# A change to a kernel

A Trainium2 kernel in raw Bass for eight cores. Each change is traced through the code before it is run; then its result is given, and at the end why.

## The inputs

From the reference program:

~~~python
D_MODEL = 1024
BATCH = 8
SEQ = 2048
DEPTH = 1
DEC_BATCH = 128
DEC_SEQ = 1
PAST_LEN = 16384
PAGE_SIZE = 128
D_CONV = D_MODEL
CONV_WIDTH = 31
D_POOL = D_MODEL
POOL_WINDOWS = (2, 4, 8, 16)
POOL_GROUPS = len(POOL_WINDOWS)
POOL_GW = D_POOL // POOL_GROUPS
POOL_MAX = 16
D_FF = ((8 * D_MODEL // 3 + 127) // 128) * 128
N_MOD = 9
D_IN = 2 * D_CONV + D_POOL + 2 * D_MODEL
DN_ALPHA = (2.0 * DEPTH) ** 0.25
DN_BETA = (8.0 * DEPTH) ** -0.25
FFN_RES = 0.5
LN_EPS = 1e-5
kernel_name = "gated_conv_pool_macaron_decoder_step"
def setup_inputs(seed: int = 0) -> dict:
    key = jax.random.key(seed)
    ks = jax.random.split(key, 32)
    f32 = jnp.float32
    def nrm(k, shape, scale):
        return jax.random.normal(k, shape, f32) * scale
    def gain(k, shape):
        return 1.0 + 0.05 * jax.random.normal(k, shape, f32)
    L = DEPTH
    return {
        "x_prompt": nrm(ks[0], (BATCH, SEQ, D_MODEL), 1.0),
        "x_sample": nrm(ks[1], (DEC_BATCH, DEC_SEQ, D_MODEL), 1.0),
        "state_conv": nrm(ks[2], (L, DEC_BATCH, CONV_WIDTH - 1, D_CONV), 0.5),
        "state_pool": nrm(ks[3], (L, DEC_BATCH, POOL_MAX - 1, D_POOL), 1.0),
        "c_prompt": nrm(ks[4], (BATCH, D_MODEL), 1.0),
        "c_sample": nrm(ks[5], (DEC_BATCH, D_MODEL), 1.0),
        "w_ada": nrm(ks[6], (L, D_MODEL, N_MOD * D_MODEL), 0.5 * D_MODEL ** -0.5),
        "b_ada": nrm(ks[7], (L, N_MOD * D_MODEL), 0.01),
        "ffn1_w_in": nrm(ks[8], (L, D_MODEL, 2 * D_FF), D_MODEL ** -0.5),
        "ffn1_w_out": nrm(ks[9], (L, D_FF, D_MODEL), DN_BETA * D_FF ** -0.5),
        "ln1_g": gain(ks[10], (L, D_MODEL)),
        "ln1_b": nrm(ks[11], (L, D_MODEL), 0.02),
        "w_in": nrm(ks[12], (L, D_MODEL, D_IN), D_MODEL ** -0.5),
        "conv_w": nrm(ks[13], (L, CONV_WIDTH, D_CONV), CONV_WIDTH ** -0.5),
        "conv_b": nrm(ks[14], (L, D_CONV), 0.02),
        "conv_ln_g": gain(ks[15], (L, D_CONV)),
        "conv_ln_b": nrm(ks[16], (L, D_CONV), 0.02),
        "w_conv_out": nrm(ks[17], (L, D_CONV, D_MODEL), D_CONV ** -0.5),
        "pool_w": nrm(ks[18], (L, POOL_GROUPS, POOL_GW, POOL_GW), POOL_GW ** -0.5),
        "pool_scale": 1.0 + 0.1 * jax.random.normal(ks[19], (L, D_POOL), f32),
        "w_pool_out": nrm(ks[20], (L, D_POOL, D_MODEL), D_POOL ** -0.5),
        "w_out": nrm(ks[21], (L, D_MODEL, D_MODEL), DN_BETA * D_MODEL ** -0.5),
        "ln2_g": gain(ks[22], (L, D_MODEL)),
        "ln2_b": nrm(ks[23], (L, D_MODEL), 0.02),
        "ffn2_w_in": nrm(ks[24], (L, D_MODEL, 2 * D_FF), D_MODEL ** -0.5),
        "ffn2_w_out": nrm(ks[25], (L, D_FF, D_MODEL), DN_BETA * D_FF ** -0.5),
        "ln3_g": gain(ks[26], (L, D_MODEL)),
        "ln3_b": nrm(ks[27], (L, D_MODEL), 0.02),
    }
~~~

## The kernel

This version passes the check below. Parts that the changes do not touch are left out, as marked.

~~~python
import numpy as np
from contextlib import ExitStack
import concourse.bass as bass
import concourse.mybir as mybir
from concourse.bass_utils import run_bass_kernel_spmd
F32 = mybir.dt.float32
BF16 = mybir.dt.bfloat16
AF = mybir.ActivationFunctionType
ALU = mybir.AluOpType
AX = mybir.AxisListType
D = 1024
KC = 8
DFF = 2816
FC = 22
NP = 1024
SW = 16
# ... lines 17 to 21 left out
SLOT = 4096
NQ = 4
NM = 256
NG = 32
# ... lines 26 to 32 left out
MIXER_RUN = 2048
# ... lines 34 to 39 left out
        self.W = w
        self.NB = nb
        self.tiles = [(c, nb) for c in range(0, w, nb)]
        self.nt = len(self.tiles)
        self.s = w > NP
GA = Grp("a", 1044, 348)
GB = Grp("b", 1024, 512)
# ... lines 47 to 53 left out
    def mark(self, *keys, step=1):
        self.n += step
        for k in keys:
            self.at[k] = self.n
        return self.sem, step
    def wait_ge(self, e, key):
        v = self.known.get(key, 0) if not self.known else self.known[key]
        if self.met.get(id(e), 0) < v:
            self.met[id(e)] = v
            e.wait_ge(self.sem, v)
# ... lines 64 to 66 left out
def emit(tables):
    nc = bass.Bass("TRN2", target_bir_lowering=False)
    def din(name, shape):
        return nc.dram_tensor(name, list(shape), F32, kind="ExternalInput").ap()
    def dout(name, shape):
        return nc.dram_tensor(name, list(shape), F32, kind="ExternalOutput").ap()
    def dscr(name, shape, dt):
        return nc.dram_tensor(name, list(shape), dt, kind="Internal").ap()
# ... lines 75 to 83 left out
    ffn_in_w = [din("ffn1_w_in", [11, 128, SLOT]), din("ffn2_w_in", [11, 128, SLOT])]
    ffn_out_w = [din("ffn1_w_out", [KC, 128, FC * 128]), din("ffn2_w_out", [KC, 128, FC * 128])]
# ... lines 86 to 96 left out
    y_d = {"a": dout("y_a", [KC, 128, NP + SW]), "b": dout("y_b", [KC, 128, NP])}
# ... lines 98 to 108 left out
    with es:
        def sb(name, shape, dt=F32):
            return es.enter_context(nc.sbuf_tensor(name, list(shape), dt))
# ... lines 112 to 124 left out
        h_t = {"a": sb("hA", [128, KC, GA.W], BF16), "b": sb("hB", [128, KC, GB.W], BF16)}
        VB = sb("VB", [128, KC * GA.W])
        VS = sb("VS", [128, NG * (GHAL + NM)], BF16)
        ring = sb("ring", [128, NSLOT, SLOT], BF16)
        scr = [sb("scr0", [128, GA.W]), sb("scr1", [128, GA.W])]
        XS = sb("XS", [128, 3, GA.W])
        mean_sb = sb("mean_sb", [128, GA.W])
        rstd_sb = sb("rstd_sb", [128, GA.W])
        R = sb("R", [128, 22976], BF16)
# ... lines 134 to 136 left out
        gls = sb("gls", [128, KC, SW])
        ups = sb("ups", [128, KC, SW])
        ctx = sb("ctx", [128, KC, SW])
        mpv = sb("mpv", [128, KC, SW])
        csb = sb("csb", [128, KC, SW])
# ... lines 142 to 144 left out
        ps = es.enter_context(nc.psum_tensor("ps", [128, 8, 512], F32))
        def hid(g, j):
            return R[:, j * g.W:(j + 1) * g.W]
# ... lines 148 to 155 left out
        xs_bf = XS[:, :, :].rearrange("p s n -> p (s n)").bitcast(BF16)
        toep = [xs_bf[:, i * 1152:(i + 1) * 1152] for i in range(5)] + [
            poolw[:, :, :, :].rearrange("p a b n -> p (a b n)")[:, 0:1152], cwv[:, :, :].rearrange("p g n -> p (g n)")]
# ... lines 159 to 166 stand in the diff
        hflat = h_t["a"][:, :, :].rearrange("p c n -> p (c n)")
# ... lines 168 to 179 left out
        class Quad:
            def __init__(self, g, hh, tbufs, other, xb, yb, cb):
# ... lines 182 to 185 left out
                H, W = self.H, 2 * self.H
# ... lines 187 to 254 left out
        def paced(st, u):
            if u <= DETOUR:
                return 1 if u < (GB if st == "f2a" else GA).nt else 0
# ... lines 258 to 272 stand in the diff
        signals = {}
        def signal(name):
            if name not in signals:
                signals[name] = Signal(es.enter_context(nc.semaphore(name)), tables.get(name, {}))
            return signals[name]
        P = signal("pe_acc")
        A = signal("act_out")
        V = signal("dve_out")
        def DM(name):
            return signal("d_" + name)
# ... lines 283 to 293 left out
            return sorted(range(5), key=lambda i: max((s - n) % NSLOT for s in ring_slots(i)))
# ... lines 295 to 300 stand in the diff
            return (2 * j + b + 4 * t) % 8
        def load_x(e, t, odd):
            a, z = tile_cols(t)
            for i in range(odd, KC, 2):
                e.dma_start(out=chunk(VB, GA, i)[:, a:z], in_=x_d["a"][i][:, a:z]).then_inc(*DM("s_x%d%d" % (i, t)).mark(0, step=16))
# ... lines 306 to 311 stand in the diff
        class Steps:
            def __init__(self):
                self.gens = []
            def add(self, g):
                self.gens.append(g)
            def step(self, n=1):
                for _ in range(n):
                    while self.gens:
                        try:
                            next(self.gens[0])
                            break
                        except StopIteration:
                            self.gens.pop(0)
            def drain(self):
                while self.gens:
                    self.step()
        def tensor_program(e):
# ... lines 329 to 342 left out
            def ada(i, w=None, direct=None):
                key = ("ada", i)
                if direct is None:
                    wsig(key, 0).wait_ge(e, key)
                    wsig(key, 1).wait_ge(e, key)
                    v = wv(key, KC, 512)
                else:
                    DM("s_a%d" % i).wait_ge(e, key)
                A.wait_ge(e, "cT")
                bk = 6 + i % 2
                take([bk], V, ("mod", i))
                ins = None
                for m in range(4):
                    for k in range(KC):
                        lt = v[:, k] if direct is None else kn(direct[k // 4], 512)[:, k % 4]
                        ins = e.matmul(ps[:, bk, m * 17:(m + 1) * 17], lt[:, m * 128:(m + 1) * 128], cT[:, k, :],
                                       start=(k == 0), stop=(k == KC - 1))
                ins.then_inc(*P.mark(key, ("lo", key), ("hi", key)))
# ... lines 361 to 376 left out
            def early(j, i0, i1):
                key = ("f1a", j // 2)
                v = wv(key, KC, 512)
                for b in range(2):
                    o = b * 256 + (j % 2) * 128
                    if i0 == 0:
                        take_group(b, GA, (A, V)[b], ("keep", j, b))
                    ins = None
                    for k in range(i0, i1):
                        wsig(key, k // 4).wait_ge(e, key)
                        for t in range(GA.nt):
                            hpre_ready(k, t)
                        ins = mmk(bank(b, GA), v[:, k, o:o + 128], hp(k), k, KC)
                    if i1 == KC:
                        ins.then_inc(*P.mark(("early", j, b)))
# ... lines 392 to 395 left out
            def first(j, b, t, k0, k1):
# ... lines 397 to 402 left out
                for k in range(k0, k1):
                    wsig(key, k // 4).wait_ge(e, key)
                    hpre_ready(k, t)
                    ins = mmk([(ps[:, bk, 0:GA.NB], t * GA.NB, GA.NB)], v[:, k, o:o + 128], hp(k), k, KC)
                if k1 == KC:
# ... lines 408 to 414 stand in the diff
                        i = 2 * j + b
# ... lines 416 to 420 left out
                    if j % 2:
                        ins.then_inc(*P.mark(("shift", j // 2), ("lo", key), ("hi", key)))
            def ffn_in(g, st, ln, hook, b0=0):
                hh = h_t[g.name]
                for blk in range(b0, FC // 2):
                    key = (st, blk)
                    v = wv(key, KC, 512)
                    for jj in range(2):
                        j = 2 * blk + jj
                        for b in range(2):
                            take_group(b, g, *((A, ("z", st, j)), (V, ("hid", st, j)))[b])
                            o = b * 256 + jj * 128
                            for k in range(KC):
                                if k % 4 == 0:
                                    wsig(key, k // 4).wait_ge(e, key)
                                if j == 2 * b0 and b == 0:
                                    h_ready(g, ln, k)
                                ins = mmk(bank(b, g), v[:, k, o:o + 128], hh[:, k, :], k, KC)
                                if k == 3 and jj and b:
                                    ins.then_inc(*P.mark(("lo", key)))
                            ins.then_inc(*P.mark(("gu", st, j, b), *([("hi", key)] if jj and b else [])))
                        hook(j)
            def winograd(g, q, st, ln, hook):
# ... lines 444 to 483 left out
                def p6(u):
# ... lines 485 to 608 left out
            def mixer(st, g, ln):
# ... lines 610 to 621 left out
                bg.drain()
# ... lines 623 to 640 left out
                bg.drain()
# ... lines 642 to 646 left out
            def tail(g, st, fin):
                n = TPARTS[2][1]
                c0 = TPARTS[2][0]
# ... lines 650 to 662 left out
                for part, (r0, rn) in enumerate(TPARTS):
                    for oc in range(KC):
                        v = wsl[oc].rearrange("p (k n) -> p k n", n=128)
                        bk = 3 * (oc % 2) + part if part < 2 else TBANK[oc % 3]
                        DM("wt%d" % oc).wait_ge(e, 0)
                        take([bk], V, ("v", st + str(part), oc))
                        for k in range(FC):
                            V.wait_ge(e, ("hid", fin, k))
                            ins = e.matmul(ps[:, bk, 0:rn], v[:, k, :], hid(g, k)[:, r0:r0 + rn],
                                           start=(k == 0), stop=(k == FC - 1))
# ... lines 673 to 680 stand in the diff
                stat(KC - 2)
                stat(KC - 1)
            ada(2)
            for j, b in EPAIRS:
                first(j, b, 0, 0, 4)
            ada(3)
            for j, b in EPAIRS:
                first(j, b, 0, 4, 8)
# ... lines 689 to 700 stand in the diff
                bg.step(paced("f1b", u))
                if u in ADA_F1B:
                    ada(ADA_F1B[u])
            winograd(GB, Q1, "f1b", "0b", hook_f1b)
            bg.drain()
# ... lines 706 to 720 left out
            bg.drain()
# ... lines 722 to 724 left out
            bg.drain()
            tail(GB, "t", "f2b")
        def scalar_program(e):
            bg = Steps()
            def act(out, in_, func, *keys, bias=0.0, scale=1.0):
                e.activation(out=out, in_=in_, func=func, bias=bias, scale=scale).then_inc(*A.mark(*keys))
            def rsqrt(g, name, tiles):
                r0, rn = tiles[0][0], sum(n for _, n in tiles)
# ... lines 733 to 740 left out
            def ln(g, name, bname, mod, tiles, behind, bk=6):
                hh = h_t[g.name]
                r0, rn = tiles[0][0], sum(n for _, n in tiles)
                for sig, key in behind:
                    sig.wait_ge(e, key)
                for i, (c0, n) in enumerate(tiles):
                    P.wait_ge(e, ("st", name, i))
                    act(mean_sb[:, c0:c0 + n], ps[:, bk, 0:n], AF.Copy, ("ms", name, i))
# ... lines 749 to 754 stand in the diff
                yield
                for k in range(KC + 2):
                    c = k - 1
                    if 0 <= c < KC:
                        v = chunk(VB, g, c)[:, r0:r0 + rn]
                        V.wait_ge(e, ("lnv", name, c))
                        act(v, v, AF.Identity, ("lnb", name, c), bias=pv(bname, c))
                        if mod is not None:
                            A.wait_ge(e, ("lnb", name, c))
                            mod_wait(e, (mod, c), (mod + 1, c))
                            act(hh[:, c, 0:NP], v[:, 0:NP], AF.Identity, ("h", name, c), bias=modp(mod, c), scale=modp(mod + 1, c))
                    yield
            def ffn_in(g, st, behind, hook, b0=0):
                for sig, key in behind:
                    sig.wait_ge(e, key)
                for j in range(2 * b0, FC):
                    z = scr[j % 2][:, 0:g.W]
# ... lines 772 to 779 stand in the diff
                log, exp = detour
# ... lines 781 to 819 left out
            def keep(j):
                P.wait_ge(e, ("early", j, 0))
                act(P3(pre[2 * j], GA), pb(0, GA), AF.Copy, ("keep", j, 0))
# ... lines 823 to 828 left out
            def scaled(t, *cs_):
                a, z = tile_cols(t)
                z = min(z, NP)
                for c in cs_:
                    x_ready(e, c, t)
                    mod_wait(e, (1, c))
# ... lines 835 to 845 stand in the diff
                V.wait_ge(e, ("cacc", st))
                act(cms, ps[:, 6, 0:NM], AF.Copy, ("cms", st))
                act(crs, ps[:, 6, 0:NM], AF.Square, ("crs", st))
# ... lines 849 to 859 left out
                for k in range(NG // 2 + 1):
                    u = k - 1
                    if u >= 0:
                        c = u // 2
                        for t in range(2):
                            gi = 2 * u + t
# ... lines 866 to 870 left out
                            act(slst[:, c % 4, gi % 4, :], conv[:, gi, :], AF.Silu, ("cs", st, gi),
                                bias=cpv[:, 2, gi:gi + 1], scale=cpv[:, 1, gi:gi + 1])
# ... lines 873 to 889 left out
            def mixer(st, g, behind, other):
# ... lines 891 to 900 left out
                bg.drain()
                def conv_unit(u):
# ... lines 903 to 914 left out
                    for t in range(2):
                        gi = 2 * u + t
# ... lines 917 to 946 left out
                bg.drain()
# ... lines 948 to 957 left out
            wsig(("ada", 3), 1).wait_ge(e, ("ada", 3))
# ... lines 959 to 962 left out
            keep_first(0)
# ... lines 964 to 976 stand in the diff
                mod_wait(e, (0, c), (1, c))
                act(h_t["b"][:, c, 0:NP], XS[:, c % 2, 0:NP], AF.Identity, ("h", "0b", c), bias=modp(0, c), scale=modp(1, c))
            V.wait_ge(e, ("hid", "f1a", FC - 1))
            for oc in range(KC):
                if oc < 7:
                    square(GA, "o1a", oc)
                if oc == 0:
                    h0b(0)
# ... lines 985 to 991 stand in the diff
                P.wait_ge(e, ("fold", n))
                if n < 8:
                    V.wait_ge(e, ("lnv", "1a", 7))
# ... lines 995 to 997 left out
            V.wait_ge(e, ("hid", "f1b", FC - 1))
# ... lines 999 to 1010 left out
            bg.drain()
            V.wait_ge(e, ("hid", "f2a", FC - 1))
# ... lines 1013 to 1016 left out
            bg.drain()
            V.wait_ge(e, ("hid", "f2b", FC - 1))
            hh = h_t["b"]
            for part, (r0, rn) in enumerate(TPARTS):
                st = "t%d" % part
                for oc in range(KC):
                    v = chunk(VB, GB, oc)[:, r0:r0 + rn]
                    V.wait_ge(e, ("v", st, oc))
                    if part < 2:
                        if oc == 2:
                            V.wait_ge(e, ("ls", st, 1))
                        if oc < 2 and part == 1:
# ... lines 1029 to 1042 stand in the diff
            V.wait_ge(e, "tvar")
            act(rstd_sb[:, c0:c0 + n], rstd_sb[:, c0:c0 + n], AF.Ln, "tln", bias=epsT[:, 1:2])
            A.wait_ge(e, "tln")
            act(rstd_sb[:, c0:c0 + n], rstd_sb[:, c0:c0 + n], AF.Exp, "trstd", scale=-0.5)
            V3 = VB[:, 0:KC * NP].rearrange("p (c n) -> p c n", n=NP)[:, :, c0:c0 + n]
# ... lines 1048 to 1053 stand in the diff
                e.tensor_tensor(out=out, in0=in0, in1=in1, op=op).then_inc(*V.mark(*keys))
            def stt(out, in0, scalar, in1, op0, op1, *keys):
                e.scalar_tensor_tensor(out=out, in0=in0, scalar=scalar, in1=in1, op0=op0, op1=op1).then_inc(*V.mark(*keys))
# ... lines 1057 to 1060 left out
            def cpy(out, in_, *keys):
                e.tensor_copy(out=out, in_=in_).then_inc(*V.mark(*keys))
# ... lines 1063 to 1066 left out
            def ada(i):
                src = ps[:, 6 + i % 2, 0:68].rearrange("p (m t) -> p m t", t=17)
                dst = modT[:, 4 * i:4 * i + 4, :]
                bb = baT[:, 4 * i:4 * i + 4].unsqueeze(2).to_broadcast([128, 4, 17])
                m = i // 2
                DM("s_p").wait_ge(e, 1)
                P.wait_ge(e, ("ada", i))
                if m in (1, 4, 7):
                    stt(dst, src, 1.0, bb, ALU.add, ALU.add, ("mod", i))
                elif m in GATE:
                    V.wait_ge(e, ("ba", m))
                    stt(dst, src, GATE[m], bb, ALU.mult, ALU.add, ("mod", i))
                else:
                    tt(dst, src, bb, ALU.add, ("mod", i))
            def ln(g, name, gname, mod, tiles, st, bk=6, bk2=None):
                hh = h_t[g.name]
                bk2 = bk + 1 if bk2 is None else bk2
                r0, rn = tiles[0][0], sum(n for _, n in tiles)
# ... lines 1085 to 1095 left out
                for k in range(KC + 2):
# ... lines 1097 to 1114 left out
                    yield
            def ffn_in(g, st, hook, b0=0):
                for j in range(2 * b0, FC):
# ... lines 1118 to 1126 stand in the diff
                key = (st, b)
                a11, a12, a21, a22 = wblock(wv(key, KC, 512))
# ... lines 1129 to 1190 left out
            def sums(g, st, name, oc, r0, n):
# ... lines 1192 to 1194 left out
                for i in range(2):
# ... lines 1196 to 1206 left out
                    last = oc == KC - 1
# ... lines 1208 to 1235 left out
            def keep(j):
                P.wait_ge(e, ("early", j, 1))
                cpy(P3(pre[2 * j + 1], GA), pb(1, GA), ("keep", j, 1))
# ... lines 1239 to 1251 left out
            def scaled_samples():
                for c in range(KC):
                    x_ready(e, c, GA.nt - 1)
                    mod_wait(e, (1, c))
# ... lines 1256 to 1270 stand in the diff
                DM("s_w").wait_ge(e, 1)
                if gi >= 7:
                    DM("tw%d" % (gi % 7)).wait_ge(e, gi - 7)
# ... lines 1274 to 1348 left out
            def conv_sums(st, u):
# ... lines 1350 to 1353 left out
                last = u == NG // 2 - 1
# ... lines 1355 to 1412 left out
            def gated(st, g, name):
                for oc in range(KC):
# ... lines 1415 to 1424 left out
                    else:
# ... lines 1426 to 1429 left out
                        if st == "mb" and 3 <= oc <= 6:
                            if oc == 3:
                                P.wait_ge(e, ("ada", 17))
# ... lines 1433 to 1440 left out
            def mixer(st, g, name, xsig):
# ... lines 1442 to 1465 left out
                bg.drain()
# ... lines 1467 to 1484 left out
                bg.drain()
# ... lines 1486 to 1509 left out
            scaled(2, 0, 2, 4, 6)
# ... lines 1511 to 1517 stand in the diff
            A.wait_ge(e, "cT")
            cpy(shb, modT[:, 0:8, :], "shb")
            for c in (0, 2, 3, 5, 7):
                mod_wait(e, (0, c), (1, c))
                x_ready(e, c, 0, 1, 2)
                tsc(h_t["a"][:, c, 0:NP], chunk(VB, GA, c)[:, 0:NP], modp(1, c), modp(0, c), ALU.mult, ALU.add, ("h", "0a", c))
# ... lines 1524 to 1537 stand in the diff
                    build_toep(2 * (j - 6))
                    build_toep(2 * (j - 6) + 1)
                if j >= 15:
# ... lines 1541 to 1547 stand in the diff
                resid(GA, "o1a", "1a", oc, 2, chunk(VB, GA, oc), True)
                if oc in ADA_O1A:
# ... lines 1550 to 1570 left out
            bg.drain()
# ... lines 1572 to 1590 left out
            bg.drain()
# ... lines 1592 to 1605 left out
            bg.drain()
            for part, (r0, rn) in enumerate(TPARTS):
                st = "t%d" % part
                for oc in range(KC):
# ... lines 1610 to 1614 left out
                    resid(GB, st, "3b%d" % part, oc, 8, slots[oc % len(slots)][:, 0:rn], False, r0, rn, ps[:, bk:bk + 1, 0:rn], part < 2)
                    if part == 2 and oc == KC - 1:
# ... lines 1617 to 1627 stand in the diff
            vs = [V3[:, 0:4, :], V3[:, 4:8, :]]
            rs = rstd_sb[:, c0:c0 + n]
# ... lines 1630 to 1643 left out
        def gpsimd_program(e):
# ... lines 1645 to 1649 left out
            def load_half(key, src, n, h):
# ... lines 1651 to 1657 left out
                e.dma_start(out=ring[:, s, a:z], in_=src[:, a:z], max_dma_last_dim=run(key, h)).then_inc(
# ... lines 1659 to 1662 left out
            def load(key, src, n=SLOT):
                reserve(key, n)
                load_half(key, src, n, 0)
                load_half(key, src, n, 1)
            def load_ada(i):
                load(("ada", i), w_ada[i])
            def ffn_in(f, st, hook, b0=0):
                for blk in range(b0, FC // 2):
                    load((st, blk), ffn_in_w[f][blk])
                    hook(2 * blk)
                    hook(2 * blk + 1)
# ... lines 1674 to 1677 left out
            def ada_direct(i):
                for h, home in enumerate(ada_home(i)):
                    e.dma_start(out=home, in_=w_ada[i][:, 2048 * h:2048 * h + 2048], max_dma_last_dim=MIXER_RUN).then_inc(
                        *DM("s_a%d" % i).mark(*([("ada", i)] if h else []), step=16))
            def load_fold(half):
# ... lines 1683 to 1687 left out
                e.dma_start(out=fold_src(half), in_=w_po[half], max_dma_last_dim=8192).then_inc(
                    *DM("s_wp%d" % half).mark(half, step=16))
            def mixer(st):
# ... lines 1691 to 1702 left out
                if st == "ma":
# ... lines 1704 to 1706 left out
                    P.wait_ge(e, ("ada", 11))
# ... lines 1708 to 1710 left out
                    P.wait_ge(e, ("ada", 12))
                    ada_direct(14)
                    P.wait_ge(e, ("ada", 13))
                    ada_direct(15)
                else:
# ... lines 1716 to 1719 left out
                    P.wait_ge(e, ("ada", 16))
# ... lines 1721 to 1730 left out
            load_half(("ada", 3), w_ada[3], SLOT, 1)
            load_half(("f1a", 0), ffn_in_w[0][0], SLOT, 1)
# ... lines 1733 to 1750 stand in the diff
                    load_fold(oc - 3)
            ffn_in(0, "f1b", lambda j: load_ada(ADA_F1B[j]) if j in ADA_F1B else None)
# ... lines 1753 to 1755 left out
            def load_in(st, b):
                load((st, b), ffn_in_w[1][b])
# ... lines 1758 to 1764 stand in the diff
                load_out(oc)
# ... lines 1766 to 1781 left out
        def sync_program(e):
            bg = Steps()
            def ln(g, name, mod, dst, tiles):
                r0, rn = tiles[0][0], sum(n for _, n in tiles)
                for i in range(len(tiles)):
                    yield
                for k in range(KC + 2):
                    c = k - 1
                    if 0 <= c < KC:
                        v = chunk(VB, g, c)[:, r0:r0 + rn]
                        A.wait_ge(e, ("lnb", name, c))
                        if mod is None:
                            nn = min(rn, (NP + SW if g.s else NP) - r0)
                            e.dma_start(out=dst[c][:, r0:r0 + nn], in_=v[:, 0:nn]).then_inc(*DM("yo%d" % c).mark((name, c), step=16))
                        else:
                            if g.s:
                                pass
                            e.dma_start(out=dst[c], in_=v).then_inc(*DM("xo%d" % c).mark((name, c), step=16))
                    yield
            def feed(st, src, name, n, c):
# ... lines 1802 to 1807 left out
                elif st == "ma":
                    P.wait_ge(e, ("ada", 15))
# ... lines 1810 to 1816 left out
                e.dma_start(out=mslot[c % 3] if st == "mb" else XS[:, c % 3, 0:n], in_=src[c]).then_inc(*DM("xi%d" % (c % 3)).mark((st, c), step=16))
            def tload(st, gi):
                if gi >= NG:
                    return
                if gi >= NTOEP:
                    P.wait_ge(e, ("conv", st, (gi - NTOEP) // 2))
                DM("tw%d" % (gi % 7)).wait_ge(e, gi)
                e.dma_start(out=toep[gi % NTOEP], in_=tp_dr[gi]).then_inc(*DM("tl%d" % (gi % NTOEP)).mark((st, gi), step=16))
            def mixer(st, g, prev, x1):
# ... lines 1826 to 1840 left out
                bg.drain()
# ... lines 1842 to 1844 left out
                def siluln(c):
                    d_ = chunk(VS, g, c)[:, 0:NP]
# ... lines 1847 to 1864 left out
            load_x(e, 0, 0)
# ... lines 1866 to 1871 stand in the diff
            for gi in range(NG):
                V.wait_ge(e, ("toep", gi))
                if gi == 1:
                    e.dma_start(out=sx480, in_=sconvT.rearrange("c p n -> p c n")).then_inc(*DM("sx480").mark(0, step=16))
# ... lines 1876 to 1883 stand in the diff
                if c == 1:
                    for gi in range(NG - 7, NG):
                        DM("tw%d" % (gi % 7)).wait_ge(e, gi)
# ... lines 1887 to 1890 left out
            bg.drain()
# ... lines 1892 to 1911 left out
            e.dma_start(out=gls_d[:, :], in_=gls[:, :, :].rearrange("p c s -> p (c s)")).then_inc(*DM("o_s").mark(0, step=16))
# ... lines 1913 to 1918 left out
            bg.drain()
# ... lines 1920 to 1925 left out
            def feed_tail(part, c):
                slots = YSLOTS[part]
                if c >= KC:
                    return
                r0, rn = TPARTS[part]
                if c >= len(slots):
                    V.wait_ge(e, ("v", "t%d" % part, c - len(slots)))
                else:
                    P.wait_ge(e, ("p", "f2b", 19 if part < 2 else 21, 3))
# ... lines 1935 to 1962 stand in the diff
            block.vector(vector_program)
# ... lines 1964 to 1989 left out
def make_in_maps(x_prompt, x_sample, state_conv, state_pool, c_prompt, c_sample,
# ... lines 1991 to 1999 left out
    V = np.zeros((32, 4, NG, ND, 4), np.float32)
# ... lines 2001 to 2022 left out
    sc, sp = f(state_conv)[0], f(state_pool)[0]
# ... lines 2024 to 2042 left out
def kernel(**inputs):
# ... lines 2044 to 2048 left out
    R = res.results
    yp, ys, ncp, npp, ncs, nps = [], [], [], [], [], []
# ... lines 2051 to 2065 left out
    return (c(np.stack(yp, axis=0)), c(np.concatenate(ys, axis=0)), c(np.stack(ncp, axis=0)[None]),
            c(np.stack(npp, axis=0)[None]), c(np.concatenate(ncs, axis=0)[None]), c(np.concatenate(nps, axis=0)[None]))
~~~

## The check

Each version is built for the chip and then run in the instruction-level simulator with its race detector on. The run must end, and the outputs must be finite and agree with the reference within bounds. A version can fail by a data race, a semaphore race, a deadlock, NaN or inf, wrong values, a read of memory that it has not written, or a refusal by the build. The simulator fills memory that was never written with NaN and refuses most reads of bytes that still belong to an earlier tile.

## Change 1, to the kernel above

~~~diff
--- before.py
+++ after.py
@@ -159,8 +159,9 @@
         XV = VB[:, :].rearrange("p (c n) -> p c n", n=GA.W)
         hpre = R[:, 14616:14616 + 8352].rearrange("p (c n) -> p c n", n=GA.W)
         shb = cin[:, :, :].rearrange("p c t -> p (c t)").bitcast(BF16)[:, 0:KC * 17].rearrange("p (c t) -> p c t", t=17)
-        pre = [XS[:, i, :] for i in range(3)] + [mean_sb[:, :], rstd_sb[:, :]] + [
-            R[:, 8352 + 2088 * i:8352 + 2088 * i + 2088].bitcast(F32) for i in range(3)]
+        rows = lambda i: R[:, i * GA.W:(i + 2) * GA.W].bitcast(F32)
+        pre = [rows(6), XS[:, 0, :], XS[:, 1, :], XS[:, 2, :], mean_sb[:, :], rows(8), rstd_sb[:, :], rows(10), rows(12)] + [
+            h_t["b"][:, :, :].rearrange("p c n -> p (c n)")[:, 2088 * i:2088 * i + 2088].bitcast(F32) for i in range(3)]
         s1, s2 = mean_sb[:, 0:512], rstd_sb[:, 0:512]
         cms, crs = mean_sb[:, 512:512 + NM], rstd_sb[:, 512:512 + NM]
         rflat = ring[:, :, :].rearrange("p s n -> p (s n)")
@@ -258,15 +259,16 @@
             return 2 if u == FC - 1 else 1 - u % 2
         MID_FOLDS = [(), (), (), (2,), (5,), (8,), (11,), (14, 15)]
         FOLDS = [(), (), (0, 1), (3, 4), (6, 7), (9, 10), (12, 13), ()]
-        ADA_F1A = {5: 4, 8: 5, 11: 6}
+        ADA_F1A = {7: 4, 9: 5, 11: 6}
         ADA_O1A = {1: 7, 3: 8}
         ADA_F1B = {4: 9, 8: 10}
+        NE = 6
         EPAIRS = ((0, 0), (0, 1), (1, 0), (1, 1))
         GATE = {2: 0.5 / ALPHA, 5: 0.5 / ALPHA, 8: 0.5 / ALPHA}
         UORD = (6, 0, 4, 2, 7, 1, 5, 3)
         SLAST = {"o1a": "1a", "o1b": "1b", "ma": "2a", "mb": "2b", "o2a": "3a"}
         TPARTS = ((0, 512), (512, 320), (832, 192))
-        TSTEP = (2, 2, 2, 1, 2, 1, 2, 2)
+        TSTEP = {"act": (2, 2, 2, 2, 1, 2, 1, 0), "dve": (3, 1, 2, 1, 2, 1, 1, 0), "sp": (2, 2, 2, 2, 2, 2, 2, 2)}
         TBANK = (2, 5, 0)
         YSLOTS = [[xsl[:, 0:512], xsl[:, 512:1024]], [xsl[:, 1024:1344], xsl[:, 1344:1664]],
                   [xsl[:, 1664 + 192 * i:1856 + 192 * i] for i in range(7)]]
@@ -295,6 +297,12 @@
         n_uses = len(ring_known)
         wsl = [hflat[:, 0:2816], hflat[:, 2816:5632]] + [rflat[:, i * 2816:(i + 1) * 2816] for i in ring_order(n_uses)] + [
             VS[:, 0:2816]]
+        def store_last(e, by, i):
+            c0, n = TPARTS[2]
+            V3 = VB[:, 0:KC * NP].rearrange("p (c n) -> p c n", n=NP)[:, :, c0:c0 + n]
+            by.wait_ge(e, ("ty", 2 * i + 1))
+            e.dma_start(out=y_d["b"][2 * i:2 * i + 2, :, c0:c0 + n].rearrange("c p n -> p c n"),
+                        in_=V3[:, 2 * i:2 * i + 2, :]).then_inc(*DM("yp%d" % i).mark(0, step=16))
         def tile_cols(t):
             return t * GA.NB, (t + 1) * GA.NB
         def ebank(j, b, t):
@@ -306,6 +314,10 @@
         def x_ready(e, c, *ts_):
             for t in ts_:
                 DM("s_x%d%d" % (c, t)).wait_ge(e, 0)
+        def bias_of(i):
+            return mpv[:, i % 8, i // 8:i // 8 + 1]
+        def sample_bias_of(i):
+            return csb[:, i, :] if i < 8 else gls[:, i - 8, :]
         def mod_wait(e, *ms):
             for m, c in ms:
                 V.wait_ge(e, ("mod", (8 * m + c) // 4))
@@ -408,7 +420,7 @@
                     ins.then_inc(*P.mark(("first%d" % t, j, b)))
             def shift_bias():
                 take([6], V, "shift1")
-                for j in range(4):
+                for j in range(NE):
                     key = ("f1a", j // 2)
                     v = wv(key, KC, 512)
                     for b in range(2):
@@ -673,8 +685,10 @@
                         ins.then_inc(*P.mark(("o", st + str(part), oc)))
                         if part == 2 and oc > 1:
                             stat(oc - 2)
-                        bg.step(1 if part < 2 else TSTEP[oc])
-                    if part != 1:
+                        if part == 2 and oc == 0:
+                            bg.drain()
+                        bg.step(1)
+                    if part == 0:
                         bg.drain()
                     if part < 2:
                         bg.add(ln_stats(g, "3b%d" % part, [(r0, rn)], *((1, 4) if part else ())))
@@ -689,12 +703,13 @@
             for t in (1, 2):
                 for j, b in EPAIRS:
                     first(j, b, t, 0, 8)
-            early(2, 0, 8)
+            for j in range(2, NE - 1):
+                early(j, 0, 8)
             ada(0, direct=[VS[:, 0:2048], VS[:, 2048:SLOT]])
             ada(1, direct=[VS[:, SLOT:SLOT + 2048], VS[:, SLOT + 2048:2 * SLOT]])
-            early(3, 0, 8)
+            early(NE - 1, 0, 8)
             shift_bias()
-            ffn_in(GA, "f1a", "0a", lambda j: ada(ADA_F1A[j]) if j in ADA_F1A else None, 2)
+            ffn_in(GA, "f1a", "0a", lambda j: ada(ADA_F1A[j]) if j in ADA_F1A else None, NE // 2)
             ffn_out(GA, "o1a", "f1a", lambda oc: ada(ADA_O1A[oc]) if oc in ADA_O1A else None)
             bg.add(ln_stats(GA, "1a", GA.tiles))
             def hook_f1b(u):
@@ -749,6 +764,8 @@
                     act(rstd_sb[:, c0:c0 + n], ps[:, bk, 0:n], AF.Square, ("ms2", name, i))
                     if i < len(tiles) - 1:
                         yield
+                if name == "3b1":
+                    yield
                 if name not in ("1a", "2b", "3a"):
                     for part in rsqrt(g, name, tiles):
                         part()
@@ -772,8 +789,8 @@
                     P.wait_ge(e, ("gu", st, j, 0))
                     if j >= 2 * b0 + 2:
                         V.wait_ge(e, ("hid", st, j - 2))
-                    if st == "f1a" and 6 <= j < 10:
-                        V.wait_ge(e, ("fe", j - 6))
+                    if st == "f1a" and NE + 1 <= j <= 2 * NE:
+                        V.wait_ge(e, ("fe", j - NE - 1))
                     act(P3(z, g), pb(0, g), AF.Silu, ("z", st, j))
                     hook(j)
             def winograd(q, st, ln, hook, detour, g0, prev):
@@ -835,11 +852,12 @@
                     act(hp(c)[:, a:z], chunk(VB, GA, c)[:, a:z], AF.Identity, ("hpre%d" % t, c), scale=modp(1, c))
             def finish_early(j):
                 a = pre[2 * j]
-                z = scr[j % 2]
+                z = scr[(j + NE - 1) % 2]
                 V.wait_ge(e, ("feb", 2 * j))
-                V.wait_ge(e, ("hid", "f1a", j + 4))
+                if j > 0:
+                    V.wait_ge(e, ("hid", "f1a", j + NE - 1))
                 A.wait_ge(e, ("keep", j, 0))
-                act(z[:, 0:NP], a[:, 0:NP], AF.Silu, ("fez0", j), bias=mpv[:, 2 * j, 0:1])
+                act(z[:, 0:NP], a[:, 0:NP], AF.Silu, ("fez0", j), bias=bias_of(2 * j))
                 act(z[:, NP:GA.W], a[:, NP:GA.W], AF.Silu, ("fez", j))
             def conv_ln(st, g):
                 P.wait_ge(e, ("cst", st))
@@ -964,13 +982,15 @@
             scaled(2, 1, 3, 5, 7)
             keep_first(1)
             keep_first(2)
-            keep(2)
+            for j in range(2, NE - 1):
+                keep(j)
             for c in (1, 4, 6):
                 x_ready(e, c, 0, 1, 2)
                 mod_wait(e, (0, c), (1, c))
                 act(h_t["a"][:, c, 0:NP], chunk(VB, GA, c)[:, 0:NP], AF.Identity, ("h", "0a", c), bias=modp(0, c), scale=modp(1, c))
-            keep(3)
-            ffn_in(GA, "f1a", [], lambda j: finish_early(j - 4) if j < 8 else None, 2)
+            keep(NE - 1)
+            finish_early(0)
+            ffn_in(GA, "f1a", [], lambda j: finish_early(j + 1 - NE) if j < 2 * NE - 1 else None, NE // 2)
             def h0b(c):
                 V.wait_ge(e, ("scs", KC - 1))
                 DM("xi%d" % (c % 2)).wait_ge(e, ("0b", c))
@@ -985,7 +1005,7 @@
                     h0b(1)
                 elif oc < 7:
                     h0b(oc + 1)
-            bg.add(ln(GA, "1a", "ln1_b", 3, GA.tiles, [(V, ("fe", 3)), (A, ("fez", 2))]))
+            bg.add(ln(GA, "1a", "ln1_b", 3, GA.tiles, [(V, ("fe", NE - 1)), (A, ("fez", NE - 1))]))
             winograd(Q1, "f1b", "1a", lambda u: bg.step(paced("f1b", u)), rsqrt(GA, "1a", GA.tiles), GA, "o1a")
             bg.drain()
             def fold_step(n):
@@ -1029,14 +1049,21 @@
                             V.wait_ge(e, ("sum", "3b0"))
                         act(scr[oc % 2][:, r0:r0 + rn], v, AF.Square, ("sq", st, oc))
                     else:
+                        if oc == 0:
+                            next(middle)
                         act(hh[:, oc, r0:r0 + rn], v, AF.Copy, ("tcp", oc))
                         if oc < KC - 1:
                             act(tsqv[:, oc, :], v, AF.Square, ("tsq", oc))
-                    bg.step(1 if part < 2 else TSTEP[oc])
+                        if oc == 0:
+                            next(middle)
+                            bg.add(middle)
+                    bg.step(1 if part < 2 else TSTEP["act"][oc])
                 if part != 1:
                     bg.drain()
-                if part < 2:
-                    bg.add(ln(GB, "3b%d" % part, "ln3_b", None, [(r0, rn)], [(V, ("lnv", "3a", 7))], *((1,) if part else ())))
+                if part == 0:
+                    bg.add(ln(GB, "3b0", "ln3_b", None, [(r0, rn)], [(V, ("lnv", "3a", 7))]))
+                elif part == 1:
+                    middle = ln(GB, "3b1", "ln3_b", None, [(r0, rn)], [(V, ("lnv", "3a", 7))], 1)
             c0, n = TPARTS[2]
             P.wait_ge(e, ("tsm", KC - 1))
             act(rstd_sb[:, c0:c0 + n], ps[:, 3, 0:n], AF.Square, "tms2")
@@ -1048,6 +1075,7 @@
             V.wait_ge(e, ("tmul", 0))
             for c in range(4):
                 act(V3[:, c, :], V3[:, c, :], AF.Identity, ("ty", c), bias=pv("ln3_b", c), scale=pv("ln3_g", c))
+            store_last(e, A, 1)
         def vector_program(e):
             bg = Steps()
             def tt(out, in0, in1, op, *keys):
@@ -1118,9 +1146,9 @@
                     z = scr[j % 2][:, 0:g.W]
                     P.wait_ge(e, ("gu", st, j, 1))
                     A.wait_ge(e, ("z", st, j))
-                    if st == "f1a" and 8 <= j < 14:
-                        V.wait_ge(e, ("fe", 3))
-                        A.wait_ge(e, ("fez", 3))
+                    if st == "f1a" and NE <= j < 14:
+                        V.wait_ge(e, ("fe", min(j - NE, NE - 1)))
+                        A.wait_ge(e, ("fez", min(j - NE, NE - 1)))
                     tt(P3(hid(g, j), g), pb(1, g), P3(z, g), ALU.mult, ("hid", st, j))
                     hook(j)
             def weight_sum(st, b, *which):
@@ -1256,15 +1284,15 @@
                 tt(hpre[:, :, NP:NP + SW], XV[:, :, NP:NP + SW], modT[:, 8:16, 1:17], ALU.mult, "hpres")
             def finish_early(j):
                 a, b = pre[2 * j], pre[2 * j + 1]
-                z = scr[j % 2]
+                z = scr[(j + NE - 1) % 2]
                 V.wait_ge(e, "shift1")
                 A.wait_ge(e, ("keep", j, 0))
                 V.wait_ge(e, ("keep", j, 1))
-                tt(a[:, NP:NP + SW], a[:, NP:NP + SW], csb[:, 2 * j, :], ALU.add, ("feb", 2 * j))
-                tt(b[:, NP:NP + SW], b[:, NP:NP + SW], csb[:, 2 * j + 1, :], ALU.add, ("feb", 2 * j + 1))
+                tt(a[:, NP:NP + SW], a[:, NP:NP + SW], sample_bias_of(2 * j), ALU.add, ("feb", 2 * j))
+                tt(b[:, NP:NP + SW], b[:, NP:NP + SW], sample_bias_of(2 * j + 1), ALU.add, ("feb", 2 * j + 1))
                 A.wait_ge(e, ("fez", j))
                 V.wait_ge(e, ("feb", 2 * j + 1))
-                stt(hid(GA, j)[:, 0:NP], b[:, 0:NP], mpv[:, 2 * j + 1, 0:1], z[:, 0:NP], ALU.add, ALU.mult, ("fe0", j))
+                stt(hid(GA, j)[:, 0:NP], b[:, 0:NP], bias_of(2 * j + 1), z[:, 0:NP], ALU.add, ALU.mult, ("fe0", j))
                 tt(hid(GA, j)[:, NP:GA.W], b[:, NP:GA.W], z[:, NP:GA.W], ALU.mult, ("fe", j), ("hid", "f1a", j))
             def build_toep(gi):
                 o = tst[:, gi % 7, :]
@@ -1511,7 +1539,8 @@
             scaled_samples()
             keep_first(1)
             keep_first(2)
-            keep(2)
+            for j in range(2, NE - 1):
+                keep(j)
             ada(0)
             ada(1)
             mod_wait(e, (0, 0), (0, 4))
@@ -1524,14 +1553,17 @@
             tt(ctx[:, :, :], XV[:, :, NP:NP + SW], modT[:, 8:16, 1:17], ALU.mult, ("hst", "0a"))
             V.wait_ge(e, ("hst", "0a"))
             tt(h_t["a"][:, :, NP:NP + SW], ctx[:, :, :], modT[:, 0:8, 1:17], ALU.add, ("hs", "0a", 7))
-            P.wait_ge(e, ("shift", 1))
-            p6 = ps[:, 6, 0:136].rearrange("p (i t) -> p i t", t=17)
-            cpy(csb[:, :, :], p6[:, :, 1:17], "shift0")
-            cpy(mpv[:, :, 0:1], p6[:, :, 0:1], "shift1")
-            keep(3)
+            P.wait_ge(e, ("shift", NE // 2 - 1))
+            p6 = ps[:, 6, 0:34 * NE].rearrange("p (i t) -> p i t", t=17)
+            cpy(csb[:, :, :], p6[:, 0:8, 1:17], "shift0")
+            cpy(gls[:, 0:2 * NE - 8, :], p6[:, 8:2 * NE, 1:17], "shift0")
+            cpy(mpv[:, :, 0:1], p6[:, 0:8, 0:1], "shift0")
+            cpy(mpv[:, 0:2 * NE - 8, 1:2], p6[:, 8:2 * NE, 0:1], "shift1")
+            keep(NE - 1)
+            finish_early(0)
             def hook_f1a(j):
-                if j < 8:
-                    finish_early(j - 4)
+                if j < 2 * NE - 1:
+                    finish_early(j + 1 - NE)
                 if j in ADA_F1A:
                     ada(ADA_F1A[j])
                 if j >= 6:
@@ -1541,7 +1573,7 @@
                     sample_conv_state(j - 15)
                 if j == FC - 1:
                     sample_conv_state(KC - 1)
-            ffn_in(GA, "f1a", hook_f1a, 2)
+            ffn_in(GA, "f1a", hook_f1a, NE // 2)
             for oc in range(KC):
                 A.wait_ge(e, ("h", "0a", 6))
                 V.wait_ge(e, ("hst", "0a"))
@@ -1617,11 +1649,16 @@
                         v = chunk(VB, GB, oc)[:, r0:r0 + rn]
                         V.wait_ge(e, ("v", st, oc))
                         tt(tsqv[:, oc, :], v, v, ALU.mult, ("tsq", oc))
-                    bg.step(1 if part < 2 else TSTEP[oc])
+                    bg.step(1 if part < 2 else TSTEP["dve"][oc])
+                    if part == 2 and oc == 0:
+                        next(middle)
+                        bg.add(middle)
                 if part != 1:
                     bg.drain()
-                if part < 2:
-                    bg.add(ln(GB, "3b%d" % part, "ln3_g", None, [(r0, rn)], st, *((1, 4) if part else ())))
+                if part == 0:
+                    bg.add(ln(GB, "3b0", "ln3_g", None, [(r0, rn)], st))
+                elif part == 1:
+                    middle = ln(GB, "3b1", "ln3_g", None, [(r0, rn)], st, 1, 4)
             c0, n = TPARTS[2]
             V3 = VB[:, 0:KC * NP].rearrange("p (c n) -> p c n", n=NP)[:, :, c0:c0 + n]
             b4 = lambda a: a.unsqueeze(1).to_broadcast([128, 4, n])
@@ -1733,18 +1770,19 @@
             for c in range(KC):
                 x_ready(e, c, 1)
             load(("f1a", 1), ffn_in_w[0][1])
+            load(("f1a", 2), ffn_in_w[0][2])
             for i in range(2):
                 e.dma_start(out=VS[:, i * SLOT:(i + 1) * SLOT], in_=w_ada[i], max_dma_last_dim=8192).then_inc(
                     *DM("s_a%d" % i).mark(("ada", i), step=16))
             def hook_f1a(j):
-                if j == 4:
+                if j == NE:
                     e.dma_start(out=mask[:, :, :], in_=mask_d.rearrange("p (c q) -> p c q", q=4)).then_inc(*DM("s_w").mark(0, step=16))
                     e.dma_start(out=cwv[:, :, :], in_=cwv_d.rearrange("p (g n) -> p g n", n=36)).then_inc(*DM("s_w").mark(1, step=16))
                 if j in ADA_F1A:
                     load_ada(ADA_F1A[j])
                 if j == 20:
                     e.dma_start(out=bones[:, :], in_=bo_d[:, :]).then_inc(*DM("s_v").mark(0, step=16))
-            ffn_in(0, "f1a", hook_f1a, 2)
+            ffn_in(0, "f1a", hook_f1a, NE // 2)
             ffn_out(0, "o1a", lambda oc: load_ada(ADA_O1A[oc]) if oc in ADA_O1A else None)
             def hook_o1b(oc):
                 if oc in (3, 4):
@@ -1758,7 +1796,7 @@
             def load_out(oc):
                 load(("o2a", oc), ffn_out_w[1][oc], FC * 128)
             def tail_weights(oc):
-                e.dma_start(out=wsl[oc], in_=ffn_out_w[1][oc], max_dma_last_dim=8192).then_inc(*DM("wt%d" % oc).mark(0, step=16))
+                e.dma_start(out=wsl[oc], in_=ffn_out_w[1][oc], max_dma_last_dim=MIXER_RUN).then_inc(*DM("wt%d" % oc).mark(0, step=16))
             for b in range(FC // 2):
                 load_in("f2a", b)
             for oc in range(KC):
@@ -1866,6 +1904,7 @@
             wsig(("ada", 3), 1).wait_ge(e, ("ada", 3))
             load_x(e, 1, 0)
             load_x(e, 2, 0)
+            DM("s_a1").wait_ge(e, ("ada", 1))
             e.dma_start(out=cws[:, :, :], in_=cws_d.rearrange("p (c k) -> p c k", k=31)).then_inc(*DM("s_k").mark(0, step=16))
             e.dma_start(out=cpv[:, :, :], in_=cpv_d.rearrange("p (r g) -> p r g", g=NG)).then_inc(*DM("s_k").mark(1, step=16))
             e.dma_start(out=invc[:, :, :, :], in_=invc_d.rearrange("p (g q m) -> p g q m", g=4, q=4)).then_inc(*DM("s_k").mark(2, step=16))
@@ -1876,8 +1915,8 @@
                 e.dma_start(out=tp_dr[gi], in_=tst[:, gi % 7, :]).then_inc(*DM("tw%d" % (gi % 7)).mark(gi, step=16))
             for c in range(KC):
                 if c < 2:
-                    V.wait_ge(e, ("fe", 2))
-                    A.wait_ge(e, ("fez", 2))
+                    V.wait_ge(e, ("fe", NE - 1))
+                    A.wait_ge(e, ("fez", NE - 1))
                 else:
                     A.wait_ge(e, ("h", "0b", c - 2))
                 e.dma_start(out=XS[:, c % 2, 0:GB.W], in_=x_d["b"][c]).then_inc(*DM("xi%d" % (c % 2)).mark(("0b", c), step=16))
@@ -1935,28 +1974,29 @@
                 DM("xo%d" % c).wait_ge(e, ("2b", c))
                 e.dma_start(out=slots[c % len(slots)][:, 0:rn], in_=xr_d["b", 2][c][:, r0:r0 + rn]).then_inc(
                     *DM("xt%d%d" % (part, c % len(slots))).mark(c, step=16))
-            for part in range(3):
-                if part == 2:
-                    bg.drain()
+            for part in range(2):
                 for c in range(len(YSLOTS[part])):
                     feed_tail(part, c)
+            bg.drain()
+            def all_landed(last):
+                for name, s in list(signals.items()):
+                    if name.startswith("d_") and name.startswith(("d_xt", "d_yo", "d_yp")) == last:
+                        s.wait_ge(e, "all")
             for part, (r0, rn) in enumerate(TPARTS):
                 for oc in range(KC):
                     feed_tail(part, oc + len(YSLOTS[part]))
-                    bg.step(1 if part < 2 else TSTEP[oc])
+                    if part == 0 and oc < len(YSLOTS[2]):
+                        feed_tail(2, oc)
+                    bg.step(1 if part < 2 else TSTEP["sp"][oc])
                 if part != 1:
                     bg.drain()
                 if part < 2:
                     bg.add(ln(GB, "3b%d" % part, None, y_d["b"], [(r0, rn)]))
-            c0, n = TPARTS[2]
-            V3 = VB[:, 0:KC * NP].rearrange("p (c n) -> p c n", n=NP)[:, :, c0:c0 + n]
-            for i in (0, 2, 1, 3):
-                (V if i > 1 else A).wait_ge(e, ("ty", 2 * i + 1))
-                e.dma_start(out=y_d["b"][2 * i:2 * i + 2, :, c0:c0 + n].rearrange("c p n -> p c n"),
-                            in_=V3[:, 2 * i:2 * i + 2, :]).then_inc(*DM("yp%d" % i).mark(0, step=16))
-            for name, s in list(signals.items()):
-                if name.startswith("d_"):
-                    s.wait_ge(e, "all")
+                if part == 1:
+                    all_landed(False)
+            for i in (0, 2, 3):
+                store_last(e, V if i > 1 else A, i)
+            all_landed(True)
         with nc.Block() as block:
             block.tensor(tensor_program)
             block.scalar(scalar_program)
~~~

### Trace

1. Inventory, in diff order.
 - `pre` grows from 8 to 12 rows: R, XS, mean_sb, rstd_sb and three slices of `h_t["b"]`.
 - `ADA_F1A` moves and `NE = 6` is added. `TSTEP` becomes per engine.
 - `store_last`, `bias_of` and `sample_bias_of` are added; the latter two use spare mpv columns and gls.
 - PE: `shift_bias` covers 6 j, tail drains move, early runs to j=5, ffn_in starts at block 3.
 - Scalar and vector: scr parity, `fe`/`fez` waits, finish_early hooks, and a `middle` generator in the tail.
 - Gpsimd: f1a block 2 is preloaded, the mask/cwv load moves to j=6, tail-weight runs are shorter.
 - Sync: an `s_a1` wait, x_b waits on `NE - 1`, a new feed order, `all_landed` split in two.

2. Rows of `pre`. `rows(6)`, `rows(8)`, `rows(10)` and `rows(12)` cover R elements 6264 to 14616, and hpre starts at 14616, so they meet exactly. The pairs are j=0: rows(6), XS0; j=1: XS1, XS2; j=2: mean, rows(8); j=3: rstd, rows(10); j=4: rows(12), hB[0:2088]; j=5: hB[2088:4176], hB[4176:6264]. hB has 8192 elements, so nothing runs out of bounds.

3. Does ffn_in overwrite a live R row? Vector waits `("fe", min(j - NE, NE - 1))`. hid 6 waits fe 0 (rows(6) done), hid 8 waits fe 2 (rows(8)), hid 10 waits fe 4 (rows(10) ended at fe 3), hid 12 waits fe 5 (rows(12) ended at fez 4). hid 0 to 5 lie below 6264. Each overwrite has its wait.

4. scr parity. finish_early(0) uses scr[1], and z(6) uses scr[0]. finish_early(1) uses scr[0] after `("hid","f1a",6)`. z(7) uses scr[1] after fe 0, z(8) uses scr[0] after fe 1, finish_early(5) uses scr[0] after hid 10, and z(12) follows fe 5. Hooks run finish_early(j-5) for j=6 to 10, so fe 5 is issued at j=10, before j=11 needs it.

5. Shift bias. i reaches 11, so 12*17 = 204 columns of bank 6, equal to `34*NE`. csb takes 8 rows, gls 4, mpv column 0 takes 8 and column 1 takes 4. `bias_of(11)` is mpv[:, 3, 1:2], written by the `"shift1"` copy. `("shift", 2)` is marked at j=5. Block 2's weights were already waited for by early(4). The counts agree.

6. Ring and queues. f1a 2 is loaded before the VS halves. At worst its reserve waits for PE's ada(2), which comes first on PE. The new `s_a1` wait on sync needs x tiles that sync issued earlier. No cycle appears. mask/cwv are issued at gpsimd j=6, after block 3's load, and vector's build_toep at j=6 waits `s_w`; PE's j=6 needs only block 3.

7. Who else uses hB while pre[9..11] live there? The live span runs from keep(4)/keep(5), before ffn_in, until finish_early(4) at j=9 and finish_early(5) at j=10. Later, `h0b` begins with `V.wait_ge(e, ("scs", KC - 1))` before writing hB. Its only other memory access is reading XS, which the xi semaphore covers. So the sample-conv-state step appears to touch hB in the passing version.

8. Which buffer is it? Two large buffers appear without printed allocation: `sx480` (8 x 480; a sync DMA from an F32 input cannot cast, so 15360 bytes) and `tst` (7 x 1152 bf16, 16128 bytes). The printed allocations are hA 16704, hB 16384, VB 33408, scr 8352, XS 12528, mean and rstd 8352, R 45952, and VS at least 16384. With a ring of, apparently, five 8192-byte slots (40960), that already passes 199000 bytes of about 208 KiB. gls and its siblings, modT, poolw and cwv are still to come. The Trainium skill's SBUF page puts usable space near 208 KiB per partition. Neither buffer has room of its own, so both are likely aliases.

9. Candidate hosts while f1a runs: R is all hid and hpre, VB holds x, hA is being read, the ring is live, and XS is 12528 bytes, too small for either. VS (free after ada 0 and 1) and hB remain, one each. Is `tst` in hB? Then h0b(0) would need the last `tw` stores, which read tst, to have completed. h0b waits only on scs, xi and mods, while sync waits for `tw` only at `c == 1`. No wait on `tw` stands before h0b(0), so that placement is less likely. `sx480` in hB fits: 7680 bf16 elements within 8192, and its last reader is covered by scs 7, exactly the wait in h0b.

10. Timing of the sx480 load. Sync runs `V.wait_ge(e, ("toep", gi))` and, at `gi == 1`, `e.dma_start(out=sx480, ...)`. No other wait stands there. Vector's hook at j=6 runs finish_early(1), then build_toep(0) and build_toep(1), which marks toep 1. So the DMA is released after fe 1. finish_early(4) then reads hB[0:2088] at j=9, and finish_early(5) reads hB[2088:6264] at j=10: ACT's Silu on pre[10], vector's `tt` and `stt` on pre[9] and pre[11]. Nothing orders those accesses with the DMA write. On sync, only the loop of the x_b loads received `("fe", NE - 1)`. Before the change no pre row lay in hB, so the toep 1 gate was enough. The declaration of `sx480` is left out, so the overlap is inferred, not read.

11. Tail. PE issues o(t2,0) and then drains the 3b1 statistics. Scalar's first `next(middle)` needs only those; vector's `next(middle)` follows its resid 0 and needs only ms/ms2. Scalar at oc=6 reaches lnb 7, which needs lnv 7, issued in vector's step at oc=6; o(t2,7) needs stat(4), so tsq 4, already issued. No deadlock there.

12. Sync tail. Slots 0 to 6 of part 2 are fed in part 0, and slot c=7 at part 2, oc=0. `all_landed(False)` skips xt, yo and yp, so no later DMA is demanded. yp1 is issued by scalar after `("ty", 3)` and counted in `all_landed(True)`, with scalar traced earlier. This closes.

13. Weighing. The scr, R, bias and tail hunks close on printed waits. The open place is hB: live pre rows until j=10 against a load released at j=6, with the alias inferred from h0b's scs wait and the space left. The forecast is an unordered DMA write against engine accesses in hB, met before any value comparison.

Verdict before the run: it fails with a data race (chance of passing: 27 in 100).

### Result

The version failed with a data race.

~~~text
RaceCondition: Single-core race (core 0)
READ(hB) without proper synchronization with prior op WRITE(hB) that updates d_sx480 to 16, but this READ only waited on d_sx480 >= 0. The prior op is SDMA packets on HWDGE queue of SP (qSPDynamicHW) engines 0,1,2,3,4,5,6,7,8,9,10,11,12,13,14,15 (#19 on engine 0).
Prior Instruction I-15705 :  SP DMACopy out=[dt.float32@hB_set:[[4096, 128], [480, 8], [1, 480]]] in=[dt.float32@sconvT_set:[[480, 128], [61440, 8], [1, 480]]] queue=qSPDynamicHW mode=Copy oob_is_err=True cce_op=AluOpType.bypass single_packet=False ant_dge_precooked=True  update:S[d_sx480]+=16
Current Instruction I-12483 : DVE TensorTensor out=[dt.float32@hB_set+1024:[[4096, 128], [1, 16]]] in=[dt.float32@hB_set+1024:[[4096, 128], [1, 16]], dt.float32@gls_set+16:[[128, 128], [1, 16]]] op=AluOpType.add  update:S[dve_out]++1
~~~

## Trying a fix

Step 10 found this fault. The SP DMA of `sconvT`, released at `gi == 1`, races the DVE add of finish_early(4): `gls_set+16` is `sample_bias_of(9)` and `hB_set+1024` is the sample part of `pre[9]`. The load must follow ("fe", 5) and ("fez", 5); `gi == 8` does so without holding back earlier stores.

~~~diff
--- before.py
+++ after.py
@@ -1911,5 +1911,7 @@
             for gi in range(NG):
                 V.wait_ge(e, ("toep", gi))
-                if gi == 1:
+                if gi == 2 * (NE - 2):
+                    V.wait_ge(e, ("fe", NE - 1))
+                    A.wait_ge(e, ("fez", NE - 1))
                     e.dma_start(out=sx480, in_=sconvT.rearrange("c p n -> p c n")).then_inc(*DM("sx480").mark(0, step=16))
                 e.dma_start(out=tp_dr[gi], in_=tst[:, gi % 7, :]).then_inc(*DM("tw%d" % (gi % 7)).mark(gi, step=16))
~~~

The toep 8 build comes in the vector hook at j=10, after finish_early(5), so the load follows every early row in hB. No cycle appears: vector issues ("fe", 5) before it needs any store behind this load, and sample_conv_state starts only at j=15. The run stopped near j=9, so later hunks, the tail and the aliases in left-out lines remain untested; they are the main risk. Chance of passing: 73 in 100.

The patched version passed the check.

The run confirms that this order satisfies the check; the patched version was not run on a chip. The patch cures the fault: the load follows the last readers of the early rows. It gives up the load's overlap with the `ffn_in` steps from j=6 to j=10. Both waits could also stand at `gi == 1`, but would then hold the `tp_dr` stores from 1 on. No run tested the tail hunks alone.

## Why change 1 failed

The rule, from the check's message and the code: a DMA write must be ordered, by a wait or an explicit drain, against every compute access to its bytes, whether that access is to come before it or after it. `sx480` covers 8 x 480 = 3840 f32 elements of hB, and the three new rows take the first 3132. In the passing kernel no `pre` row lay in hB, so the toep 1 gate was enough.

A chip could give wrong values too (not run): the engines are unsynchronized, and the load can overwrite live sums.

The trace in hindsight. Steps 9 and 10 decided the verdict, and they hold: `sx480` lies in hB, and its load is released at j=6, before the reads at j=9 and j=10. Step 7 has one false detail: XS is not the only other memory that `h0b` reads, for it also takes `modp(0, c)` and `modp(1, c)` as bias and scale. `mod_wait` covers those, so the inference from the scs wait stands. Steps 7 to 9 inferred the alias, since `sx480`'s declaration is left out, and the message confirms it at offset 0 of hB. Recounted: 7680 bf16 elements within 8192, rows ending at 6264, and a byte sum of 199024 with the assumed ring. "apparently, five" ring slots was a guess; the alias in hB does not depend on it. The placement of `tst` stays inferred. The closures of steps 3, 4, 5, 11 and 12 agree with the printed lines; step 11 also rests on the body of vector's `ln`, which is left out. The failing run does not test the tail; the patched version keeps those lines and passed.

To carry over. When a change parks live rows in a borrowed buffer, list every other tenant of its bytes, DMA loads included, and check that each one either ends before the first write of the new rows or is released only after their last access.
